# A change to a kernel

A Trainium2 kernel in Tile. Each change is traced through the code before it is run; then its result is given, and at the end why.

## The inputs

From the reference program:

~~~python
D_MODEL = 1024
BATCH = 1
SEQ = 1024
DEPTH = 1
CTX_LEN = 256
GRID_W = 64
D_SSM = D_MODEL
SSM_HEADDIM = 64
SSM_HEADS = D_SSM // SSM_HEADDIM
SSM_GROUPS = 2
D_STATE = 128
D_CONV = 5
CHUNK = 128
D_POOL = D_MODEL
POOL_WINDOWS = (2, 4, 8, 16)
POOL_GROUP = D_POOL // len(POOL_WINDOWS)
D_MIX = D_SSM + D_POOL
D_XBC = D_SSM + 2 * SSM_GROUPS * D_STATE
D_IN_PROJ = D_SSM + D_XBC + 2 * SSM_HEADS + D_POOL
D_FF = 4 * D_MODEL
EPS = 1e-6
IN_SPLITS = (D_SSM, D_SSM + D_XBC, D_SSM + D_XBC + 2 * SSM_HEADS)
kernel_name = "hybrid_ssd_pool_dit_block"
_first_inputs = setup_inputs
_narrow_inputs = setup_inputs
~~~

The reference program's inputs, by name, type and shape:

~~~text
x: float32 [1, 1024, 1024]
c: float32 [1, 1024]
ctx: float32 [1, 256, 1024]
c_ctx: float32 [1024]
w_ada: float32 [1, 1024, 6144]
b_ada: float32 [1, 6144]
pre_mix_g: float32 [1, 1024]
post_mix_g: float32 [1, 1024]
pre_mlp_g: float32 [1, 1024]
post_mlp_g: float32 [1, 1024]
w_in: float32 [1, 1024, 3616]
conv_w: float32 [1, 5, 1536]
conv_b: float32 [1, 1536]
dt_bias: float32 [1, 2, 16]
a_log: float32 [1, 2, 16]
d_skip: float32 [1, 16]
ssm_norm_w: float32 [1, 1024]
pool_w: float32 [1, 4, 256, 256]
pool_scale: float32 [1, 1024]
w_out: float32 [1, 2048, 1024]
w_mlp1: float32 [1, 1024, 4096]
w_mlp2: float32 [1, 4096, 1024]
~~~

## The kernel

This version passes the check below. Parts that the changes do not touch are left out, as marked.

~~~python
from contextlib import ExitStack
import numpy as np
import concourse.bass as bass
import concourse.tile as tile
from concourse import mybir
F32 = mybir.dt.float32
F32R = mybir.dt.float32r
AF = mybir.ActivationFunctionType
ALU = mybir.AluOpType
PSUM = bass.MemoryType.PSUM
DRAM = bass.MemoryType.DRAM
P = 128
KT = 8
T = 1024
TB = 512
TC = 256
NB = T // TB
NCL = T // P
NCC = TC // P
H = 16
GW = 64
GR = T // GW
EPS = 1e-6
WINDOWS = (2, 4, 8, 16)
_VEC = {}
_NV = 0
# ... lines 27 to 32 left out
_MATS = ("ident", "U", "L", "SU", "SL", "ones", "c1024", "c512", "sel")
PX, PB, PC, PZ, PU = 0, 8, 10, 12, 20
def hybrid_block(ctx, tc, A):
    nc = tc.nc
    ve, ac, gp, pe, sy = nc.vector, nc.scalar, nc.gpsimd, nc.tensor, nc.sync
    class Pool:
        def __init__(self, stack, name, bufs, width=TB, nsq=4, **kw):
            kw.setdefault("reuse_waits", "tile")
            self.pool = stack.enter_context(tc.tile_pool(name=name, bufs=bufs, **kw))
            self.width, self.nsq = width, nsq
        def tile(self, *a, **kw):
            return self.pool.tile(*a, **kw)
    def new_pool(stack, name, bufs, **kw):
        return Pool(stack, name, bufs, **kw)
    const = ctx.enter_context(tc.tile_pool(name="const", bufs=1))
    dram = ctx.enter_context(tc.tile_pool(name="dram", bufs=1, space=DRAM))
    psd = ctx.enter_context(tc.tile_pool(name="psd", bufs=3, space=PSUM))
    psy = ctx.enter_context(tc.tile_pool(name="psy", bufs=1, space=PSUM))
    psm = ctx.enter_context(tc.tile_pool(name="psm", bufs=2, space=PSUM))
    poolA = ctx.enter_context(tc.tile_pool(name="poolA", bufs=4))
    wp = ctx.enter_context(tc.tile_pool(name="wp", bufs=2))
    def dense_ps(name):
        return psd.tile([P, TB], F32, tag="d", name=name)
    def pair_ps(name):
        return psm.tile([P, 2, TB], F32, tag="m", name=name)
    def misc_ps(name):
        return pair_ps(name)[:, 0]
    def stt(out, in0, s, in1, op0, op1):
        return ve.scalar_tensor_tensor(out=out, in0=in0, scalar=s, in1=in1, op0=op0, op1=op1)
    def stt_acc(out, a, b, total):
        return ve.scalar_tensor_tensor(out=out, in0=a, scalar=1.0, in1=b, op0=ALU.mult, op1=ALU.mult,
                                accum_out=total)
    def tt(out, a, b, op, eng=ve):
        eng.tensor_tensor(out=out, in0=a, in1=b, op=op)
    def act(out, in_, f, bias=0.0, scale=1.0):
        return ac.activation(out=out, in_=in_, func=f, bias=bias, scale=scale)
    def after(ins, prev):
        tc.add_manual_dep(
            ins.ins, prev.ins.name,
            mybir.DependencyInfo(mybir.DependencyClass.NoSync, mybir.DependencyReason.DATA),
            reason="order")
        return ins
    def ln_exp_tables():
        tc.keep_in_program_order(ac.preload_act_table_set("natural_log_exp_and_others"))
    vec = const.tile([P, _NV], F32, name="vec")
    sy.dma_start(vec, A["vec"])
    mats = const.tile([P, len(_MATS), P], F32, name="mats")
    sy.dma_start(mats, A["mats"])
    eps = const.tile([P, 1], F32, name="eps")
# ... lines 82 to 84 left out
    M = {n: mats[:, i, :] for i, n in enumerate(_MATS)}
    def V(name, i=0, n=None):
        a, b = _VEC[name]
        return vec[:, a + i : (b if n is None else a + i + n)]
    def load_raw(src, k=KT):
        raw = wp.tile([P, KT, P], F32, tag="raw", name="raw")
        sy.dma_start(raw[:, :k], src)
        return raw, k
    last_split = [None]
    def split_raw(raw, k=KT):
        hi = wp.tile([P, KT, P], F32R, tag="whi", name="whi")
        last_split[0] = act(hi[:, :k], raw[:, :k], AF.Copy)
        lo = wp.tile([P, KT, P], F32R, tag="wlo", name="wlo")
        tt(lo[:, :k], raw[:, :k], hi[:, :k].bitcast(F32), ALU.subtract)
        return hi, lo
    W = A["w_in"]
    order = [W[PB], W[PB + 1]] + [W[PX + m] for m in range(8)]
# ... lines 102 to 113 left out
    def fetch_raw(upto):
        while len(raws) < min(upto, len(order)):
            src = order[len(raws)]
            if isinstance(src, tuple):
                raws.append(load_raw(A["pool_w"][src[1]].rearrange("p m k c -> p (m k) c"), 4))
            else:
                raws.append(load_raw(src))
    def fetch(upto):
        while len(loaded) < min(upto, len(order)):
            fetch_raw(len(loaded) + 1)
            loaded.append(split_raw(*raws[len(loaded)]))
    def next_piece(ahead=1):
        i = used[0]
        used[0] += 1
        fetch(i + 1 + ahead)
        return loaded[i]
    last_mm = [None]
    def mm3(out, w, rhs, k0=0, kn=KT, rk0=0, start=True, stop=True, cols=None):
        whi, wlo = w
        rhi, rlo = rhs
        c = slice(None) if cols is None else cols
        for k in range(kn):
            a, b = whi[:, k0 + k, :], wlo[:, k0 + k, :]
            r, s = rhi[:, rk0 + k, c], rlo[:, rk0 + k, c]
            ins = pe.matmul(out, a, r, start=start and k == 0, stop=False)
            first = ins if k == 0 else first
            pe.matmul(out, a, s, start=False, stop=False)
            last_mm[0] = pe.matmul(out, b, r, start=False, stop=stop and k == kn - 1)
        return first
    def split(src, hi, lo):
        act(hi, src, AF.Copy)
        tt(lo, src, hi.bitcast(F32), ALU.subtract)
    class SumSq:
        def __init__(self, n, nk, name, pool):
            self.pair = pair_ps(name)
            self.ps = self.pair[:, 0]
            self.n, self.nk, self.k, self.q, self.pool = n, nk, 0, [], pool
        def tmp(self):
            return self.pool.tile([P, self.pool.width], F32, tag="sq", name="sq", bufs=self.pool.nsq)[:, : self.n]
        def add(self, src, later=False, sq=None):
            sq = self.tmp() if sq is None else sq
            ins = act(sq, src, AF.Square)
            self.q.append(sq)
            if len(self.q) == 4 and not later:
                self.round()
            return ins
        def round(self):
            mms = [pe.matmul(self.ps[32 * g : 32 * g + 32, : self.n], M["ones"][:, :32], self.q[g],
                             start=self.k == 0, stop=self.k + 4 == self.nk) for g in range(4)]
            self.q = []
            self.k += 4
            return mms[0]
        def rstd(self, comb, r=None):
# ... lines 167 to 172 left out
            if r is None:
                r = self.pool.tile([P, self.pool.width], F32, tag="rs_r", name="rs_r", bufs=1)[:, :n]
# ... lines 175 to 180 left out
    def modulated(src, r, G, sh, hi, lo, pool):
        n = src.shape[-1]
        t = pool.tile([P, pool.width], F32, tag="modt", name="modt", bufs=2)[:, :n]
        stt(t, src, G, r, ALU.mult, ALU.mult)
        act(hi, t, AF.Identity, bias=sh)
        return stt(lo, t, sh, hi.bitcast(F32), ALU.add, ALU.subtract)
    ada1 = const.tile([P, 16, 2], F32, name="ada1")
    G1 = const.tile([P, 8, 2], F32, name="G1")
    ada2 = const.tile([P, 32], F32, name="ada2")
    dtb = const.tile([P, 2, H], F32, name="dtb")
    aneg = const.tile([P, 2, H], F32, name="aneg")
    esR = ctx.enter_context(ExitStack())
    hctx = new_pool(esR, "hctx", 1, side="right")
    hc_hi = hctx.tile([P, KT, TC], F32R, name="hc_hi")
    hc_lo = hctx.tile([P, KT, TC], F32R, name="hc_lo")
# ... lines 196 to 198 left out
    cs = stW.tile([P, 8, 32], F32, name="cs")
# ... lines 200 to 202 left out
    xc = stW.tile([P, KT, TC], F32, name="xc")
    sy.dma_start(xc, A["ctxT"])
    wada = []
    for j in range(4):
        for hf in range(2):
            w = stW.tile([P, 4, TB], F32, tag="wada", name="wada", bufs=4)
# ... lines 209 to 216 left out
    def ada_mm(j):
        ps = dense_ps("adaps")
        for k in range(KT):
            g = k % 4
            last = pe.matmul(ps[32 * g : 32 * g + 32, :], cs[:, k, :], wada[2 * j + k // 4][:, k % 4, :],
                             start=k < 4, stop=k >= 4)
        ada_last.append(last)
        row = stW.tile([P, TB], F32, tag="row", name="row", bufs=2)
        act(row, ps, AF.Copy)
        return row
# ... lines 227 to 250 left out
    def ctx_early(j):
        for i in range(2):
            first = mm3(early[i][:, :TC], loaded[i], hc, k0=2 * j, kn=2, rk0=2 * j, start=j == 0, stop=j == 3)
            if i == 0 and j == 0:
                after(first, ada_last[3])
# ... lines 256 to 264 left out
    for b in range(NB):
        x_t = st0.tile([P, KT, TB], F32, name=f"xb{b}")
# ... lines 267 to 273 left out
    h_hi = [poolA.tile([P, KT, TB], F32R, tag="A", name=f"h_hi{b}") for b in range(NB)]
    h_lo = [poolA.tile([P, KT, TB], F32R, tag="A", name=f"h_lo{b}") for b in range(NB)]
    hb = [(h_hi[b], h_lo[b]) for b in range(NB)]
    last_exp, x_done = [None], [None]
    def x_norm():
        for b in range(NB):
# ... lines 280 to 288 left out
            for k in range(KT):
                x_done[0] = modulated(xb[b][:, k, :], r, G1[:, k, 0:1], ada1[:, k, 0:1], h_hi[b][:, k, :],
                          h_lo[b][:, k, :], st0)
                if k % 2:
                    yield
    def step(g, n=1):
        for _ in range(n):
            next(g, None)
# ... lines 297 to 306 left out
    w_l = ssd.tile([P, 2, NCL, H], F32, name="w_l")
    et_l = ssd.tile([P, NCL, 2, H], F32, name="et_l")
    LH = ssd.tile([P, KT, 2, P], F32R, name="LH")
    RH = [ssd.tile([P, TB], F32R, name=f"RH{i}") for i in range(2)]
    NSL = ssd.tile([P, P], F32R, name="NSL")
    NSU = ssd.tile([P, P], F32R, name="NSU")
    Ir = ssd.tile([P, P], F32R, name="Ir")
    w_c = ssd.tile([P, 2, NCC, H], F32, name="w_c")
    et_c = ssd.tile([P, 2, NCC, H], F32, name="et_c")
    s0_d = dram.tile([KT, P, 2, P], F32, name="s0_d")
    rows_d = dram.tile([H, 2, NCL, P], F32, name="rows_d")
    rh_d = dram.tile([H, 2, 2, NCL, P], F32, name="rh_d")
    lh_d = dram.tile([H, 2, NCL, 4, P], F32, name="lh_d")
    yg_d = dram.tile([KT, P, T], F32, name="yg_d")
    def dt_dense(hl, n, out):
        ps = dense_ps("dt_ps")
        for k in range(KT):
            g = k % 4
            o = ps[32 * g : 32 * g + 32, :n]
            pe.matmul(o, wdt[:, k, :], hl[0][:, k, :].bitcast(F32), start=k < 4, stop=False)
        for k in range(KT):
            g = k % 4
            o = ps[32 * g : 32 * g + 32, :n]
            pe.matmul(o, wdt[:, k, :], hl[1][:, k, :].bitcast(F32), start=False, stop=k >= 4)
        act(out, ps[:, :n], AF.Copy)
    def dt_chain(raws, nch, w_o, et_o, lat, pool):
        nn = nch * H
        sh = [P, 2, nch, H]
        def new(name):
            return pool.tile(sh, F32, name=name, tag=name)
        def fl(t):
            return t.rearrange("p a b c -> p (a b c)")
# ... lines 339 to 366 left out
        if lat:
# ... lines 368 to 373 left out
            rows = pool.tile([P, 2, P], F32, name="rows")
            ldt = pool.tile([P, 2, P], F32, name="ldt")
            act(rows, pa[:, 0, : 2 * P].rearrange("p (a b) -> p a b", a=2), AF.Copy)
            act(ldt, pa[:, 1, : 2 * P].rearrange("p (a b) -> p a b", a=2), AF.Copy)
            rsp = pool.tile([P, 2, 2, P], F32R, name="rsp")
            bsp = pool.tile([P, 2, 4, P], F32R, name="bsp")
# ... lines 380 to 406 left out
    def conv_taps(pad, n, i, out, center=None):
        w0, _ = _VEC["conv_w"]
        def wc(j):
            return vec[:, w0 + i * 5 + j : w0 + i * 5 + j + 1]
        if center is None:
            first = ve.tensor_scalar(out=out, in0=pad[:, 2 : 2 + n], scalar1=wc(2), scalar2=V("conv_b", i, 1),
                                     op0=ALU.mult, op1=ALU.add)
            after(first, x_done[0])
        for j in (0, 1, 3, 4):
            stt(out, pad[:, j : j + n], wc(j), out, ALU.mult, ALU.add)
    def conv_center(ps, i, out):
        w0, _ = _VEC["conv_w"]
        act(out, ps, AF.Identity, bias=V("conv_b", i, 1), scale=vec[:, w0 + i * 5 + 2 : w0 + i * 5 + 3])
# ... lines 420 to 423 left out
    wdt = cp.tile([P, KT, 32], F32, name="wdt")
    sy.dma_start(wdt, A["w_dt"])
    padc = cp.tile([P, 10, TC + 4], F32, name="padc")
    ve.memset(padc[:, :, 0:2], 0.0)
    ve.memset(padc[:, :, TC + 2 : TC + 4], 0.0)
    Bc = cp.tile([P, 2, NCC, P], F32, name="Bc")
# ... lines 430 to 438 left out
    dtr_c = cp.tile([P, TC], F32, name="dtr_c")
    dt_dense(hc, TC, dtr_c)
    for _ in xn:
# ... lines 442 to 444 left out
    Btok = ssb.tile([P, 2, NCL, P], F32, name="Btok")
    Cf = ssb.tile([P, 2, T], F32, name="Cf")
    CB = ssb.tile([P, 2, NCL, P], F32, name="CB")
    def ctx_work():
        ch = dt_chain(dtr_c, NCC, w_c, et_c, False, cp)
        fs = {}
        def feat(i):
            f = cp.tile([P, TC], F32, tag="cfeat", name="cfeat", bufs=10)
            conv_taps(padc[:, i], TC, (8, 9, 0, 1, 2, 3, 4, 5, 6, 7)[i], f)
            after(act(f, f, AF.Silu), last_exp[0])
            fs[i] = f
        def flip(i):
# ... lines 457 to 464 left out
            xt = cp.tile([P, TC], F32, tag="cxt", name="cxt", bufs=2)
            act(xt, pt[:, :TC], AF.Copy)
            xw = cp.tile([P, 2, NCC, P], F32, tag="cxw", name="cxw", bufs=3)
# ... lines 468 to 475 left out
        def states(i):
# ... lines 477 to 482 left out
            sf = cp.tile([P, 2, P], F32, tag="csf", name="csf", bufs=2)
# ... lines 484 to 505 left out
    def dense_blocks(w, evict, order_=(0, 1)):
        for b in order_:
            ps = dense_ps("dn")
            mm3(ps, w, hb[b])
            evict(b, ps)
    esL = ctx.enter_context(ExitStack())
    lp = new_pool(esL, "lp", 1)
    padl = [lp.tile([P, T + 4], F32, name=f"padl{i}") for i in range(2)]
# ... lines 514 to 516 left out
    Bf = lp.tile([P, 2, T], F32, name="Bf")
    dtr = lp.tile([P, T], F32, name="dtr_l")
    ind = lp.tile([P, TB], F32, name="ind")
# ... lines 520 to 525 left out
        after(act(t, M[n], AF.Copy, scale=sc), last_exp[0])
# ... lines 527 to 529 left out
    def lat_bc(i, w, blocks, pad):
        out = Bf[:, i] if i < 2 else Cf[:, i - 2]
        def ev(b, ps):
            act(pad[:, 2 + b * TB : 2 + (b + 1) * TB], ps, AF.Copy)
            conv_center(ps, 8 + i, out[:, b * TB : (b + 1) * TB])
        dense_blocks(w, ev, blocks)
    def lat_conv(i, pad):
        out = Bf[:, i] if i < 2 else Cf[:, i - 2]
        conv_taps(pad, T, 8 + i, out, True)
        act(out, out, AF.Silu)
# ... lines 540 to 556 left out
    for _ in lat_dt:
        pass
    for _ in cw:
# ... lines 560 to 581 left out
    pad = xp.tile([P, T + 4], F32, name="padx")
    ve.memset(pad[:, 0:2], 0.0)
    ve.memset(pad[:, T + 2 : T + 4], 0.0)
    def xs_tokens(m, f):
        xt = xp2.tile([P, NCL, P], F32, tag="xst", name="xst")
        xw = xp.tile([P, NCL, 2, P], F32, tag="xw", name="xw")
# ... lines 588 to 602 left out
    def xs_states(m, xw):
        g = m // 4
        S = xp.tile([P, NCL - 1, 2, P], F32, tag="S", name="S")
        S0 = xp2.tile([P, 2, P], F32, tag="S0", name="S0")
        sy.dma_start(S0, s0_d[m])
        for j0 in (0, 4):
            st = pair_ps("st").rearrange("p a (b q) -> p (a b) q", q=256)
# ... lines 610 to 625 left out
    def state_in(S, d, cc):
        j = cc - 1 if d == 0 else NCL - 2 - cc
        return S[0][:, d] if j < 0 else S[1][:, j, d]
    def load_rows(m, b):
        rh = RH[(2 * m + b) % 2]
        bs = slice(4 * b, 4 * b + 4)
        for l in range(2):
            gp.dma_start(rh[l : P : 32, :], rh_d[2 * m : 2 * m + 2, :, l, bs, :].rearrange("h d c t -> (h d) (c t)"))
        E = xp2.tile([P, 2, TB], F32, tag="E", name="E")
        for hh in range(2):
            sy.dma_start(
                E[hh * 64 : (hh + 1) * 64].rearrange("p d (c t) -> p d c t", t=P),
                rows_d[2 * m + hh : 2 * m + hh + 1, :, bs, :].broadcast_to([64, 2, 4, P]),
            )
        return rh, E
    def decays(m, b, rh, D):
        pa = [pair_ps("arg") for _ in range(2)]
        for d, mask in ((0, NSL), (1, NSU)):
            for hh in range(2):
                pe.matmul(pa[hh][:, d], mask, Ir.unsqueeze(1).broadcast_to([P, 4, P]), start=True, stop=False)
        for hh in range(2):
            for d in range(2):
                g = 32 * (2 * hh + d)
                pe.matmul(pa[hh][:, d], LH[g : g + 18, m, b], rh[g : g + 18, :], start=False, stop=True)
        for hh in range(2):
            act(D[:, hh], pa[hh], AF.Exp)
    def mats_y(m, b, D):
        g = m // 4
        tt(D[:, :, 0], D[:, :, 0], D[:, :, 1], ALU.add)
        for hh in range(2):
            tt(D[:, hh, 0], D[:, hh, 0],
               CB[:, g, 4 * b : 4 * b + 4].rearrange("p c t -> p (c t)"), ALU.mult)
    def off_out(m, b, S, E):
        g = m // 4
        po = pair_ps("off")
        for c in range(4):
            cc = b * 4 + c
            for d in range(2):
                pe.matmul(po[:, d, c * P : (c + 1) * P], state_in(S, d, cc), Cf[:, g, cc * P : (cc + 1) * P],
                          start=True, stop=True)
        tt(E, po, E, ALU.mult)
        tt(E[:, 0], E[:, 0], E[:, 1], ALU.add)
    def y_out(m, b, D, E, xt, xsf, zs):
        yp = psy.tile([P, TB], F32, tag="y", name="y")
# ... lines 670 to 680 left out
    crow = xp.tile([P, 1024], F32, name="crow")
    sy.dma_start(crow, A["c_row"].broadcast_to([P, 1024]))
    act(crow, crow, AF.Silu)
    c_d = dram.tile([1, 1024], F32, name="c_d")
    sy.dma_start(c_d, crow[0:1, :])
    def ada_rest(i, wt, crow):
        sy.dma_start(wt, A["w_ada2"][i])
        return stt_acc(wt, wt, crow, ada2[:, i : i + 1])
    pv = None
    for m in range(9):
# ... lines 691 to 695 left out
        if m < 8:
            w = next_piece()
            f = xp2.tile([P, T], F32, tag="xsf", name="xsf")
            def ev(b, ps):
                act(pad[:, 2 + b * TB : 2 + (b + 1) * TB], ps, AF.Copy)
                conv_center(ps, m, f[:, b * TB : (b + 1) * TB])
            dense_blocks(w, ev, (0,))
        if pv is not None:
            D = xp.tile([P, 2, 2, TB], F32, tag="D", name="D")
# ... lines 705 to 710 left out
        if pv is not None:
# ... lines 712 to 714 left out
            for i in range(2 * q, 2 * q + 2):
                ada_rest(i, xp.tile([P, 1024], F32, tag="wa2", name="wa2"), crow)
        if m < 8:
            act(f, f, AF.Silu)
        if pv is not None:
            D = xp.tile([P, 2, 2, TB], F32, tag="D", name="D")
# ... lines 721 to 723 left out
        if m < 8:
            w = next_piece()
            zs = xp2.tile([P, T], F32, tag="zs", name="zs")
# ... lines 727 to 734 left out
        if m < 8:
            S = xs_states(m, xw)
# ... lines 737 to 740 left out
    Gm = const.tile([P, 8], F32, name="Gm")
    G2 = const.tile([P, 8], F32, name="G2")
    Gf = const.tile([P, 8], F32, name="Gf")
# ... lines 744 to 748 left out
    def y_tile(i, name, dt=F32):
        return yq.tile([P, 4, TB], dt, tag=f"y{i}", name=name)
    BG = [(b, g) for b in range(NB) for g in range(2)]
    yn = {}
    d_d = dram.tile([KT, P, T], F32, name="d_d")
    o_d = dram.tile([NB, P, KT, TB], F32, name="o_d")
# ... lines 755 to 762 left out
    edge = up.tile([P, 4, GR + GW], F32, name="edge")
    WM = WINDOWS[-1]
    BOX = GR * GW
# ... lines 766 to 774 left out
        rs = []
# ... lines 776 to 796 left out
    def box_tile(name, l):
        return ux.tile([P, BOX], F32, tag=("ra", "rb")[l % 2], name=name)
    def box_input(gi, w):
# ... lines 800 to 802 left out
        cu_t = cup.tile([P, GR * (GW + WM - 1)], F32, tag="cu", name="cu")
# ... lines 804 to 807 left out
        def ev(b, ps):
            act(cu[:, b * 8 : (b + 1) * 8, h2 : h2 + GW], ps.rearrange("p (a b) -> p a b", b=GW), AF.Copy)
        dense_blocks(w, ev)
        return cu
    def box_diff(gi, m, cu):
# ... lines 813 to 816 left out
        ru_t = up.tile([P, (GR + WM - 1) * GW], F32, tag="ru", name="ru")
# ... lines 818 to 837 left out
        dv = up.tile([P, GR, GW], F32, tag="dv", name="dv")
        ncl = GW // nh
        for hf in range(nh):
            cs_ = slice(hf * ncl, (hf + 1) * ncl)
            src, n = ru[:, :, cs_], GR + wd - 1
            for l in range(lev):
                s_ = 1 << l
                n -= s_
                if l == lev - 1:
                    dst = dv[:, :, cs_]
                else:
                    dst = box_tile("br", l)[:, : n * ncl].rearrange("p (a b) -> p a b", b=ncl)
                tt(dst, src[:, 0:n, :], src[:, s_ : s_ + n, :], ALU.add)
                src = dst
        for a, b in ((0, h2), (GR - h2 + 1, GR)):
            if a < b:
# ... lines 854 to 856 left out
    def out_ssm(m):
        w = next_piece()
        for b in range(NB):
            ps = dense_ps("mixp")
            mm3(ps, w, yn[b, 0], kn=4, stop=False)
            mm3(ps, w, yn[b, 1], k0=4, kn=4, start=False)
            t = sg.tile([P, TB], F32, tag="sg", name="sg")
            act(t, ps, AF.Copy)
            sy.dma_start(o_d[b][:, m], t)
    def pool_mm(gi):
        w = next_piece()
        for b in range(NB):
            dr = dp.tile([P, 2, TB], F32, tag="dr", name="dr")
            sy.dma_start(dr, d_d[2 * gi : 2 * gi + 2, :, b * TB : (b + 1) * TB].rearrange("k p t -> p k t"))
            dh = dp.tile([P, 2, TB], F32R, tag="dh", name="dh")
            dl = dp.tile([P, 2, TB], F32R, tag="dl", name="dl")
            split(dr, dh, dl)
            ps = pair_ps("pw")
            for mm in range(2):
                m = gi * 2 + mm
# ... lines 877 to 880 left out
    yn_steps = y_norm()
    step(yn_steps)
    sy.dma_start(edge.rearrange("p a b -> p (a b)"), A["edge"].broadcast_to([P, 4 * (GR + GW)]))
    box = []
    pm = None
    nu = 0
    for kind, i in units:
        if kind == "u":
            gi = i // 2
            box.append((gi, i, box_input(gi, next_piece())))
            nu += 1
            if nu > 1:
                box_diff(*box.pop(0))
            if nu in (2, 3, 4):
                step(yn_steps, (0, 0, 5, 2, 3)[nu])
            if nu == 3:
                esY.close()
                ux = new_pool(esU, "ux", 1)
        elif kind == "o":
            out_ssm(i)
            if box and nu == 8:
                box_diff(*box.pop(0))
        else:
            if pm is None:
                esK.close()
                esU.close()
                pm = [(poolA.tile([P, KT, TB], F32R, tag="A", name=f"pm_hi{b}"),
                       poolA.tile([P, KT, TB], F32R, tag="A", name=f"pm_lo{b}")) for b in range(NB)]
                esD = ctx.enter_context(ExitStack())
                dp = new_pool(esD, "dp", 2, side="right")
                crow2 = dp.tile([P, 1024], F32, name="crow2", bufs=1)
                sy.dma_start(crow2, c_d.broadcast_to([P, 1024]))
            pool_mm(i)
            for j in range(16 + 2 * i, 18 + 2 * i):
                ada_rest(j, dp.tile([P, 1024], F32, tag="wa2", name="wa2"), crow2)
# ... lines 916 to 920 left out
    poolB = new_pool(ctx, "poolB", 2)
    t3 = new_pool(ctx, "t3", 1)
    zp = new_pool(ctx, "zp", 1)
    esX = ctx.enter_context(ExitStack())
    wx = new_pool(esX, "wx", 1, side="right")
    x1_d = dram.tile([NB, P, KT, TB], F32, name="x1_d")
    hid_d = [dram.tile([P, 8, 4, TB], F32, name=f"hid_d{c}") for c in range(4)]
    def z_tile(i, name, dt=F32):
        return zp.tile([P, KT, TB], dt, tag="Z" + i, name=name)
    def z_op(i):
        return zp.tile([P, 2, 4, TB], F32R, tag="Z" + i, name="hop")
    def a_op():
        return poolA.tile([P, 2, 4, TB], F32R, tag="A", name="hop")
    def split_op(op, src):
        act(op[:, 0], src, AF.Copy)
        tt(op[:, 1], src, op[:, 0].bitcast(F32), ALU.subtract)
    mix = [z_tile("ab"[b], f"mix{b}") for b in range(NB)]
    for b in range(NB):
        for h0 in (0, 2, 4, 6):
            sy.dma_start(mix[b][:, h0 : h0 + 2], o_d[b][:, h0 : h0 + 2])
    xr = []
    for b in range(NB):
        xr.append(poolB.tile([P, KT, TB], F32, tag="B", name="xr"))
# ... lines 944 to 946 left out
    def ada_load(j):
        sy.dma_start(gt[:, 1 + j % 3], A["w_ada2"][24 + j])
    def ada_sum(j):
        wt = gt[:, 1 + j % 3]
        stt_acc(wt, wt, gt[:, 0], ada2[:, 24 + j : 25 + j])
    mix_ssq = [None, None]
    def out_pool(m, blocks):
        w = next_piece()
        for b in blocks:
            ps = dense_ps("mixp")
            mm3(ps, w, pm[b])
            tt(mix[b][:, m], mix[b][:, m], ps, ALU.add)
    def mix_norm(b):
        ssq = mix_ssq[b]
        r = ssq.rstd("c1024")
        yield
        ssq = SumSq(TB, KT, "xms", t3)
        for half in range(2):
            for k in range(4 * half, 4 * half + 4):
# ... lines 966 to 973 left out
        for k in range(KT):
            stt(xr[b][:, k], mix[b][:, k], G2[:, k : k + 1], r, ALU.mult, ALU.mult)
            act(xr[b][:, k], xr[b][:, k], AF.Identity, bias=sh2[:, k : k + 1])
            if k % 4 == 3 and b == 0:
                hop[b, k // 4] = a_op()
                split_op(hop[b, k // 4], xr[b][:, k - 3 : k + 1])
                yield
        if b:
            hop[1, 0] = z_op("b")
            split_op(hop[1, 0], xr[b][:, 0:4])
            yield
            split_op(hop[1, 1], xr[b][:, 4:8])
    hop = {}
    def step_(g, n=1):
        for _ in range(n):
            if g is not None:
                next(g, None)
    for j in range(2):
        ada_load(j)
    for m in (0, 1):
        out_pool(m, (0, 1))
    mix_ssq[0] = SumSq(TB, KT, "mms", t3)
    for m in range(2, 8):
        out_pool(m, (0,))
        for k in (0, 1) if m == 2 else (m - 1,):
            mix_ssq[0].add(mix[0][:, k])
        ada_sum(m - 2)
        ada_load(m)
    n0 = mix_norm(0)
    mix_ssq[1] = SumSq(TB, KT, "mms", t3)
    for m in range(2, 8):
        out_pool(m, (1,))
        if m == 2:
            mix_ssq[0].add(mix[0][:, 7])
            ada_sum(6)
            ada_sum(7)
        step(n0, (0, 0, 1, 2, 1, 2, 0, 0)[m])
        if m == 6:
            for _ in n0:
# ... lines 1013 to 1020 left out
    ORDER = (1, 2, 6, 5, 7, 3, 4)
    BLK = {1: 0, 2: 1, 3: 2, 5: 3, 6: 4, 7: 5, 4: 6}
    def wload(src):
        if wraw:
            r1 = wp.tile([P, KT, P], F32, tag="raw", name="raw")
        else:
            r1 = wx.tile([P, KT, P], F32, tag="raw2", name="raw2", bufs=2)
        sy.dma_start(r1, src[0])
        r2 = wx.tile([P, KT, P], F32, tag="raw2", name="raw2", bufs=2)
        sy.dma_start(r2, src[1])
        return r1, r2
    def wsplit(i, src):
        if i < 3:
            o = wx.tile([P, 2, 4, P], F32R, tag="wx", name="wop", bufs=3)
        else:
            o = wp.tile([P, 2, 4, P], F32R, tag=("whi", "wlo")[(i - 3) % 2], name="wop")
        split_op(o, src)
        return o
    def wgen(raw, out):
        r1, r2 = raw
        a11, a12, a21, a22 = r1[:, 0:4], r1[:, 4:8], r2[:, 0:4], r2[:, 4:8]
        s2 = t3.tile([P, 4, P], F32, tag="s2", name="s2")
        tt(a21, a11, a21, ALU.subtract)
        tt(s2, a22, a21, ALU.subtract)
        out[1] = wsplit(0, a11)
        yield
        tt(a11, a11, s2, ALU.add)
        out[2] = wsplit(1, a12)
        yield
        tt(a12, a12, s2, ALU.subtract)
        out[6] = wsplit(2, s2)
        yield
        out[5] = wsplit(3, a11)
        yield
        out[7] = wsplit(4, a21)
        yield
        out[3] = wsplit(5, a12)
        yield
        out[4] = wsplit(6, a22)
        yield
    S1 = [(c, j) for c in range(4) for j in range(4)][3:]
    S2 = [(c, o) for c in range(4) for o in range(4)][:-2]
    srcs = [(A["w_mlp1"][8 * c + j], A["w_mlp1"][8 * c + 4 + j]) for c, j in S1]
    srcs += [(A["w_mlp2"][c, o], A["w_mlp2"][c, o + 4]) for c, o in S2]
    wraw, wops, at = [], [], [0]
    def wraw_upto(n):
        while len(wraw) < min(n, len(srcs)):
            wraw.append(wload(srcs[len(wraw)]))
    def next_gen():
        i = len(wops)
        if i == len(srcs):
            return None
        wraw_upto(i + 1)
        wops.append({})
        return wgen(wraw[i], wops[i])
    def mm_op(ps, w, h, start):
        for k in range(4):
            a, b_ = w[:, 0, k], w[:, 1, k]
            r, s = h[:, 0, k], h[:, 1, k]
            pe.matmul(ps, a, r, start=start and k == 0, stop=False, skip_group_check=not start)
            pe.matmul(ps, a, s, start=False, stop=False, skip_group_check=not start)
            pe.matmul(ps, b_, r, start=False, stop=k == 3, skip_group_check=not start)
    def s_pair(w, ops, evac, beside):
        x = dense_ps("sx")
        yw = pair_ps("syw")
        y, v = yw[:, 0], yw[:, 1]
        bank = {1: x, 6: x, 7: x, 4: x, 5: y, 3: y, 2: v}
        gen = next_gen()
        for p in ORDER:
            mm_op(bank[p], w[p], ops[p], p in (1, 5, 2))
            evac(p, bank[p])
            step_(gen)
            beside(p)
            if p == 1:
                wraw_upto(len(wops) + 1)
    def mm_plain(w, b):
        ps = dense_ps("m1")
        for kh in range(2):
            o = hop[b, kh]
            mm3(ps, w, (o[:, 0], o[:, 1]), k0=4 * kh, kn=4, start=kh == 0, stop=kh == 1)
        return ps
    def relu2(out, ps):
        act(out, ps, AF.Relu)
        act(out, out, AF.Square)
    hd = z_tile("a", "hid0")
    n1 = mix_norm(1)
    hop5 = a_op()
    hop[1, 1] = a_op()
    held = []
    for i in range(6):
        held.append((i, mm_plain(next_piece(), 0)))
        step(n1)
        if i:
            relu2(hd[:, held[0][0]], held[0][1])
            held.pop(0)
    for _ in n1:
        pass
    relu2(hd[:, 5], held[0][1])
    for p in range(3):
        gp.dma_start(hid_d[0][:, 0:2, p], hd[:, 2 * p : 2 * p + 2])
    h0, h1 = xr
    lo4, hi4 = slice(0, 4), slice(4, 8)
    wraw_upto(1)
    gen0 = next_gen()
    step_(gen0)
    def hm_sums():
        tt(h0[:, lo4], h1[:, lo4], h0[:, lo4], ALU.subtract)
        split_op(hop5, h0[:, lo4])
        yield
        tt(h1[:, lo4], h1[:, hi4], h1[:, lo4], ALU.subtract)
        yield
        tt(h1[:, hi4], h1[:, hi4], h0[:, lo4], ALU.subtract)
        yield
        tt(h0[:, hi4], h0[:, hi4], h1[:, hi4], ALU.subtract)
        yield
    hs = hm_sums()
    stg = z_tile("c", "stg")
    def t_sums(b11, b12, b21, b22, t):
        tt(t[:, 0], b12, b11, ALU.subtract)
        tt(t[:, 2], b22, b12, ALU.subtract)
        tt(t[:, 1], b22, t[:, 0], ALU.subtract)
        tt(t[:, 3], b21, t[:, 1], ALU.subtract)
    for p in range(3):
        for i in range(2):
            ps = mm_plain(next_piece(), 1)
            step_(hs)
            relu2(stg[:, (7, 0)[i]], ps)
        if p == 1:
            step_(gen0, 2)
        t_sums(hd[:, 2 * p], stg[:, 7], hd[:, 2 * p + 1], stg[:, 0], stg[:, 1:5])
        gp.dma_start(hid_d[0][:, 2:7, p], stg[:, 0:5])
    hops = {1: hop[0, 0], 2: hop[0, 1], 3: hop[1, 1], 5: hop5}
    hops[6] = z_op("b")
    split_op(hops[6], h1[:, hi4])
    step_(gen0, 4)
    wraw_upto(2)
    hops[7] = z_op("a")
    split_op(hops[7], h1[:, lo4])
    hops[4] = z_op("c")
    split_op(hops[4], h0[:, hi4])
    late = [None]
    def hidden(c, j):
        st = poolB.tile([P, KT, TB], F32, tag="B", name="stage")
        keep = {}
        def snap(ps):
            t = t3.tile([P, TB], F32, tag="sq", name="snap", bufs=4)
            act(t, ps, AF.Copy)
            return t
        def sq(k):
            act(st[:, k], st[:, k], AF.Relu)
            act(st[:, k], st[:, k], AF.Square)
        def evac(p, ps):
            if p in (1, 6, 5):
                keep[p] = snap(ps)
            elif p == 2:
                tt(st[:, 0], keep[1], ps, ALU.add)
                sq(0)
            elif p == 7:
                tt(st[:, 2], keep[5], ps, ALU.add)
                sq(2)
            elif p == 3:
                tt(st[:, 7], keep[6], ps, ALU.add)
                sq(7)
            else:
                relu2(st[:, 1], ps)
        def finish():
            t_sums(st[:, 0], st[:, 7], st[:, 1], st[:, 2], st[:, 3:7])
            n = 8 if c == 3 else 7
            gp.dma_start(hid_d[c][:, 0:n, j], st[:, 0:n])
        return evac, finish
    slots = {}
    def refill(c, p):
        o = a_op() if p in (1, 2, 5, 3) else z_op({6: "b", 7: "a", 4: "c"}[p])
        load_op(o, c, BLK[p])
        slots[p] = o
    def load_op(o, c, blk):
        for k in range(4):
            s = t3.tile([P, TB], F32, tag="sq", name="hraw", bufs=4)
            sy.dma_start(s, hid_d[c][:, blk, k])
            act(o[:, 0, k], s, AF.Copy)
            tt(o[:, 1, k], s, o[:, 0, k].bitcast(F32), ALU.subtract)
    done = None
    for i, (c, j) in enumerate(S1):
        evac, finish = hidden(c, j)
        prev_done = done
        last = i == len(S1) - 1
        def beside(p):
            if p == 1 and prev_done:
                prev_done()
            if last and p not in (3, 4):
                refill(0, p)
        s_pair(wops[i], hops, evac, beside)
        done = finish
    done()
    refill(0, 3)
    refill(0, 4)
    acc = [poolB.tile([P, KT, TB], F32, tag="B", name=f"acc{b}") for b in range(NB)]
    def add_up(t, ps, first):
        if first:
            act(t, ps, AF.Copy)
        else:
            tt(t, t, ps, ALU.add)
    for i, (c, o) in enumerate(S2):
        a11, a12, a21, a22 = (acc[b][:, m] for m in (o, o + 4) for b in range(NB))
        def evac(p, ps):
            t = {1: a11, 2: a11, 6: a12, 3: a12, 7: a22, 5: a22, 4: a21}[p]
            add_up(t, ps, c == 0 and p in (1, 6, 5, 4))
        ops = dict(slots)
        def beside(p):
            if o == 3:
                refill(c + 1, p)
        s_pair(wops[len(S1) + i], ops, evac, beside)
    esX.close()
    fin = new_pool(ctx, "fin", 1, side="right")
    x1 = [fin.tile([P, KT, TB], F32, tag="x1", name="x1"), None]
    sy.dma_start(x1[0], x1_d[0])
    b12 = z_op("c")
    fops = {(0, 0): slots[1], (0, 1): slots[2], (1, 0): b12, (1, 1): slots[3]}
    wq = [zp.tile([P, 2, 2, KT, P], F32R, tag="Z" + i, name="wq") for i in "ba"]
    MO = (0, 4, 1, 5, 2, 6, 3, 7)
    def final(b, cols):
        n = cols.stop - cols.start
        ssq = SumSq(n, KT, "fms", t3)
        def finished(m):
            ssq.add(acc[b][:, m, cols])
            act(acc[b][:, m, cols], acc[b][:, m, cols], AF.Copy, scale=Gf[:, m : m + 1])
        for i, m in enumerate(MO[4:]):
            w = wq[i // 2][:, i % 2]
            if b == 0:
                raw, _ = load_raw(A["w_mlp2"][3, m])
                act(w[:, 0], raw, AF.Copy)
                tt(w[:, 1], raw, w[:, 0].bitcast(F32), ALU.subtract)
            ps = dense_ps("m2")[:, :n]
            for kh in range(2):
                op = fops[b, kh]
                mm3(ps, (w[:, 0], w[:, 1]), (op[:, 0], op[:, 1]), k0=4 * kh, kn=4, start=kh == 0,
                    stop=kh == 1, cols=cols)
            if i < 2:
                finished(MO[2 * i])
                finished(MO[2 * i + 1])
            tt(acc[b][:, m, cols], acc[b][:, m, cols], ps, ALU.add)
            yield
            if i == 1:
                finished(MO[4])
                finished(MO[5])
            if i > 1:
                finished(m)
        r = ssq.rstd("c1024")
        for h0 in range(0, KT, 2):
            ks = slice(h0, h0 + 2)
            a = acc[b][:, ks, cols]
            tt(a, a, r.unsqueeze(1).broadcast_to([P, 2, n]), ALU.mult)
            tt(a, a, x1[b][:, ks, cols], ALU.add)
            sy.dma_start(A["out"][b][:, ks, cols], a)
            yield
    parts = [final(0, slice(0, TB)), final(1, slice(0, 256)), final(1, slice(256, 512))]
    step(parts[0], 2)
    load_op(b12, 3, 7)
    step(parts[0], 2)
    x1[1] = poolA.tile([P, KT, TB], F32, tag="A", name="x1")
    sy.dma_start(x1[1], x1_d[1])
    for prev_p, p in zip(parts, parts[1:]):
        for m in range(4):
            step(p)
            step(prev_p)
    for _ in parts[2]:
        pass
def _pieces(w):
    k, n = w.shape
    return np.ascontiguousarray(w.reshape(k // P, P, n // P, P).transpose(2, 1, 0, 3))
def _cols(v):
    return np.ascontiguousarray(v.reshape(-1, P).T)
# ... lines 1293 to 1342 left out
def kernel(**inputs):
# ... lines 1344 to 1347 left out
    aps = {
        k: nc.dram_tensor("in_" + k, v.shape, mybir.dt.from_np(v.dtype), kind="ExternalInput").ap()
        for k, v in a.items()
    }
    aps["out"] = nc.dram_tensor("out_0", (NB, P, KT, TB), F32, kind="ExternalOutput").ap()
# ... lines 1353 to 1358 left out
~~~

## The check

Each version is built for the chip and then run in the instruction-level simulator with its race detector on. The run must end, and the outputs must be finite and agree with the reference within bounds. A version can fail by a data race, a semaphore race, a deadlock, NaN or inf, wrong values, a read of memory that it has not written, or a refusal by the build. The simulator fills memory that was never written with NaN and refuses most reads of bytes that still belong to an earlier tile. Tile gives a tile its slot at its first write; tiles of one tag take their slots in the order in which the code first writes them, while other ready work may be reordered; a deadlock over slots is found when the kernel is built. The race detector takes semaphore waits and drains, with what follows from them, as order. Queue order serves between TensorE's matmuls and transposes, except in the row-tile case below; on another engine it does not order a compute instruction's write after an earlier compute instruction's read, whatever the distance. It also counts as data races, when nothing orders them, two engines on one PSUM bank and 32-partition quadrant, reads included; two matmuls from different row tiles of one tiling mode into one bank and quadrant; and two Pool instructions in which different Q7 cores both read or both write the same 16 partitions, the cores being counted from each operand's start partition. A wait on an engine's compute instruction covers its earlier compute instructions. Most reads of SBUF or PSUM bytes last written under another tensor's name are refused, padding included.

## Change 1, to the kernel above

~~~diff
--- before.py
+++ after.py
@@ -1021,58 +1021,69 @@
     ORDER = (1, 2, 6, 5, 7, 3, 4)
     BLK = {1: 0, 2: 1, 3: 2, 5: 3, 6: 4, 7: 5, 4: 6}
     def wload(src):
-        if wraw:
-            r1 = wp.tile([P, KT, P], F32, tag="raw", name="raw")
-        else:
-            r1 = wx.tile([P, KT, P], F32, tag="raw2", name="raw2", bufs=2)
-        sy.dma_start(r1, src[0])
-        r2 = wx.tile([P, KT, P], F32, tag="raw2", name="raw2", bufs=2)
-        sy.dma_start(r2, src[1])
-        return r1, r2
-    def wsplit(i, src):
+        rs = []
+        for i in range(2):
+            if len(wraw) % 2:
+                rs.append(wp.tile([P, KT, P], F32, tag="raw", name="raw"))
+            else:
+                rs.append(wx.tile([P, KT, P], F32, tag="raw2", name="raw2", bufs=2))
+            sy.dma_start(rs[i], src[i])
+        return rs
+    nsplit = [0]
+    def wsplit(src):
+        i = nsplit[0] % 7
+        nsplit[0] += 1
         if i < 3:
             o = wx.tile([P, 2, 4, P], F32R, tag="wx", name="wop", bufs=3)
         else:
             o = wp.tile([P, 2, 4, P], F32R, tag=("whi", "wlo")[(i - 3) % 2], name="wop")
         split_op(o, src)
         return o
-    def wgen(raw, out):
-        r1, r2 = raw
+    def wgen(i):
+        r1, r2 = wraw[i]
+        out = wops[i]
         a11, a12, a21, a22 = r1[:, 0:4], r1[:, 4:8], r2[:, 0:4], r2[:, 4:8]
-        s2 = t3.tile([P, 4, P], F32, tag="s2", name="s2")
+        out[1] = wsplit(a11)
         tt(a21, a11, a21, ALU.subtract)
+        s2 = t3.tile([P, 4, P], F32, tag=("s2", "rs_r")[i % 2], name="s2")
         tt(s2, a22, a21, ALU.subtract)
-        out[1] = wsplit(0, a11)
         yield
         tt(a11, a11, s2, ALU.add)
-        out[2] = wsplit(1, a12)
+        out[2] = wsplit(a12)
         yield
         tt(a12, a12, s2, ALU.subtract)
-        out[6] = wsplit(2, s2)
-        yield
-        out[5] = wsplit(3, a11)
-        yield
-        out[7] = wsplit(4, a21)
-        yield
-        out[3] = wsplit(5, a12)
-        yield
-        out[4] = wsplit(6, a22)
+        out[6] = wsplit(s2)
+        yield
+        out[5] = wsplit(a11)
+        yield
+        out[7] = wsplit(a21)
+        yield
+        out[3] = wsplit(a12)
+        yield
+        out[4] = wsplit(a22)
         yield
     S1 = [(c, j) for c in range(4) for j in range(4)][3:]
     S2 = [(c, o) for c in range(4) for o in range(4)][:-2]
     srcs = [(A["w_mlp1"][8 * c + j], A["w_mlp1"][8 * c + 4 + j]) for c, j in S1]
     srcs += [(A["w_mlp2"][c, o], A["w_mlp2"][c, o + 4]) for c, o in S2]
-    wraw, wops, at = [], [], [0]
+    groups = [(0, 1)] + [(i,) for i in range(2, 11)] + [(i, i + 1) for i in range(11, len(srcs), 2)]
+    seq = [(i, p) for gr in groups for p in ORDER for i in gr]
+    wraw, wops, wg, at = [], {}, {}, [0]
     def wraw_upto(n):
         while len(wraw) < min(n, len(srcs)):
             wraw.append(wload(srcs[len(wraw)]))
-    def next_gen():
-        i = len(wops)
-        if i == len(srcs):
-            return None
-        wraw_upto(i + 1)
-        wops.append({})
-        return wgen(wraw[i], wops[i])
+    def next_op():
+        if at[0] == len(seq):
+            return
+        i, p = seq[at[0]]
+        at[0] += 1
+        if p == 1:
+            wraw_upto(i + 1)
+            wops[i] = {}
+            wg[i] = wgen(i)
+        next(wg[i], None)
+        if p == 4:
+            wraw_upto(i + 3)
     def mm_op(ps, w, h, start):
         for k in range(4):
             a, b_ = w[:, 0, k], w[:, 1, k]
@@ -1080,19 +1091,19 @@
             pe.matmul(ps, a, r, start=start and k == 0, stop=False, skip_group_check=not start)
             pe.matmul(ps, a, s, start=False, stop=False, skip_group_check=not start)
             pe.matmul(ps, b_, r, start=False, stop=k == 3, skip_group_check=not start)
-    def s_pair(w, ops, evac, beside):
-        x = dense_ps("sx")
-        yw = pair_ps("syw")
-        y, v = yw[:, 0], yw[:, 1]
-        bank = {1: x, 6: x, 7: x, 4: x, 5: y, 3: y, 2: v}
-        gen = next_gen()
+    def s_group(gr, ops, evacs, beside):
+        bank = {}
+        for i in gr:
+            x = dense_ps("sx")
+            yw = pair_ps("syw")
+            y, v = yw[:, 0], yw[:, 1]
+            bank[i] = {1: x, 6: x, 7: x, 4: x, 5: y, 3: y, 2: v}
         for p in ORDER:
-            mm_op(bank[p], w[p], ops[p], p in (1, 5, 2))
-            evac(p, bank[p])
-            step_(gen)
-            beside(p)
-            if p == 1:
-                wraw_upto(len(wops) + 1)
+            for i, evac in zip(gr, evacs):
+                mm_op(bank[i][p], wops[i].pop(p), ops[p], p in (1, 5, 2))
+                evac(p, bank[i][p])
+                next_op()
+                beside(p, i == gr[-1])
     def mm_plain(w, b):
         ps = dense_ps("m1")
         for kh in range(2):
@@ -1121,8 +1132,7 @@
     h0, h1 = xr
     lo4, hi4 = slice(0, 4), slice(4, 8)
     wraw_upto(1)
-    gen0 = next_gen()
-    step_(gen0)
+    next_op()
     def hm_sums():
         tt(h0[:, lo4], h1[:, lo4], h0[:, lo4], ALU.subtract)
         split_op(hop5, h0[:, lo4])
@@ -1146,24 +1156,31 @@
             step_(hs)
             relu2(stg[:, (7, 0)[i]], ps)
         if p == 1:
-            step_(gen0, 2)
+            fetch(len(order))
+            wraw_upto(2)
+            for _ in range(2):
+                next_op()
         t_sums(hd[:, 2 * p], stg[:, 7], hd[:, 2 * p + 1], stg[:, 0], stg[:, 1:5])
         gp.dma_start(hid_d[0][:, 2:7, p], stg[:, 0:5])
     hops = {1: hop[0, 0], 2: hop[0, 1], 3: hop[1, 1], 5: hop5}
     hops[6] = z_op("b")
     split_op(hops[6], h1[:, hi4])
-    step_(gen0, 4)
-    wraw_upto(2)
+    next_op()
+    next_op()
+    hops[4] = z_op("c")
+    split_op(hops[4], h0[:, hi4])
     hops[7] = z_op("a")
     split_op(hops[7], h1[:, lo4])
-    hops[4] = z_op("c")
-    split_op(hops[4], h0[:, hi4])
-    late = [None]
-    def hidden(c, j):
+    next_op()
+    next_op()
+    def hidden(c, j, apart):
         st = poolB.tile([P, KT, TB], F32, tag="B", name="stage")
         keep = {}
-        def snap(ps):
-            t = t3.tile([P, TB], F32, tag="sq", name="snap", bufs=4)
+        def snap(p, ps):
+            if p == 1 and apart:
+                t = t3.tile([P, TB], F32, tag="sq", name="snap", bufs=4)
+            else:
+                t = st[:, {1: 0, 6: 7, 5: 2}[p]]
             act(t, ps, AF.Copy)
             return t
         def sq(k):
@@ -1171,7 +1188,7 @@
             act(st[:, k], st[:, k], AF.Square)
         def evac(p, ps):
             if p in (1, 6, 5):
-                keep[p] = snap(ps)
+                keep[p] = snap(p, ps)
             elif p == 2:
                 tt(st[:, 0], keep[1], ps, ALU.add)
                 sq(0)
@@ -1188,48 +1205,79 @@
             n = 8 if c == 3 else 7
             gp.dma_start(hid_d[c][:, 0:n, j], st[:, 0:n])
         return evac, finish
-    slots = {}
-    def refill(c, p):
-        o = a_op() if p in (1, 2, 5, 3) else z_op({6: "b", 7: "a", 4: "c"}[p])
-        load_op(o, c, BLK[p])
-        slots[p] = o
-    def load_op(o, c, blk):
+    slots, queue = {}, []
+    def op_pieces(o, c, blk):
         for k in range(4):
             s = t3.tile([P, TB], F32, tag="sq", name="hraw", bufs=4)
             sy.dma_start(s, hid_d[c][:, blk, k])
+            queue.append((o, k, s))
+    def convert(n):
+        for o, k, s in queue[:n]:
             act(o[:, 0, k], s, AF.Copy)
             tt(o[:, 1, k], s, o[:, 0, k].bitcast(F32), ALU.subtract)
-    done = None
-    for i, (c, j) in enumerate(S1):
-        evac, finish = hidden(c, j)
-        prev_done = done
-        last = i == len(S1) - 1
-        def beside(p):
-            if p == 1 and prev_done:
-                prev_done()
-            if last and p not in (3, 4):
-                refill(0, p)
-        s_pair(wops[i], hops, evac, beside)
-        done = finish
-    done()
-    refill(0, 3)
-    refill(0, 4)
+        del queue[:n]
+    class Refill:
+        def __init__(self):
+            self.ready, self.n, self.todo, self.fresh = [], 0, 0, set()
+        def start(self, c):
+            assert not (self.ready or queue or self.todo)
+            self.c, self.todo = c, 7
+        def __call__(self, p, freed):
+            if queue:
+                convert(2 if self.n % 2 == 0 else 1)
+                self.n += 1
+            if self.todo and freed:
+                self.ready.append(p)
+                self.fresh.discard(p)
+                self.todo -= 1
+            if self.ready and not queue:
+                p = self.ready.pop(0)
+                o = a_op() if p in (1, 2, 5, 3) else z_op({6: "b", 7: "a", 4: "c"}[p])
+                op_pieces(o, self.c, BLK[p])
+                slots[p] = o
+                self.fresh.add(p)
+    refill = Refill()
+    done = []
+    for gr in groups:
+        if gr[0] >= len(S1):
+            break
+        hid = [hidden(*S1[i], i == 0 or len(gr) == 2 and i == gr[1]) for i in gr]
+        first, ends = list(done), [h[1] for h in hid]
+        done = ends
+        if gr[-1] == len(S1) - 1:
+            refill.start(0)
+        def beside(p, last):
+            if first:
+                first.pop(0)()
+            if p == 4 and len(ends) == 2:
+                ends.pop(0)()
+            refill(p, last)
+        s_group(gr, hops, [h[0] for h in hid], beside)
+    for d in done:
+        d()
     acc = [poolB.tile([P, KT, TB], F32, tag="B", name=f"acc{b}") for b in range(NB)]
     def add_up(t, ps, first):
         if first:
             act(t, ps, AF.Copy)
         else:
             tt(t, t, ps, ALU.add)
-    for i, (c, o) in enumerate(S2):
+    def adder(c, o):
         a11, a12, a21, a22 = (acc[b][:, m] for m in (o, o + 4) for b in range(NB))
         def evac(p, ps):
             t = {1: a11, 2: a11, 6: a12, 3: a12, 7: a22, 5: a22, 4: a21}[p]
             add_up(t, ps, c == 0 and p in (1, 6, 5, 4))
-        ops = dict(slots)
-        def beside(p):
-            if o == 3:
-                refill(c + 1, p)
-        s_pair(wops[len(S1) + i], ops, evac, beside)
+        return evac
+    class Slots:
+        def __getitem__(self, p):
+            assert p in refill.fresh and not any(slots[p] is q[0] for q in queue)
+            return slots[p]
+    for gr in groups:
+        if gr[0] < len(S1):
+            continue
+        c, o = S2[gr[0] - len(S1)]
+        if o == 2:
+            refill.start(c + 1)
+        s_group(gr, Slots(), [adder(*S2[i - len(S1)]) for i in gr], refill)
     esX.close()
     fin = new_pool(ctx, "fin", 1, side="right")
     x1 = [fin.tile([P, KT, TB], F32, tag="x1", name="x1"), None]
@@ -1274,8 +1322,11 @@
             sy.dma_start(A["out"][b][:, ks, cols], a)
             yield
     parts = [final(0, slice(0, TB)), final(1, slice(0, 256)), final(1, slice(256, 512))]
-    step(parts[0], 2)
-    load_op(b12, 3, 7)
+    op_pieces(b12, 3, 7)
+    step(parts[0], 1)
+    convert(2)
+    step(parts[0], 1)
+    convert(2)
     step(parts[0], 2)
     x1[1] = poolA.tile([P, KT, TB], F32, tag="A", name="x1")
     sy.dma_start(x1[1], x1_d[1])
~~~

### Trace

1. The diff, hunk by hunk.
- `wload`: both raws of an even source use `raw2` (wx, 2 slots), both raws of an odd source use `raw` (wp, 2 slots). `wsplit` picks its slot from `nsplit % 7`. In `wgen` the split of `a11` moves first, and `s2` alternates tags `s2` and `rs_r` (t3).
- `groups`, `seq` and `next_op` interleave two generators and load raws up to `i + 3` at `p == 4`.
- `s_group`: one `psd` tile and one `psm` pair per member.
- Prologue: `next_op` calls, `fetch(len(order))`, `hops[4]` before `hops[7]`.
- `hidden`: snapshots go into `st` or `sq`. `Refill` puts raw pieces in `sq` (4 slots) and converts them later, with build-time asserts.
- Tail: `op_pieces(b12, 3, 7)` with two `convert(2)`, three `step` calls.

2. Counts. S1 has 13 entries, S2 has 14, `srcs` has 27. The groups are (0,1), singles 2 to 10, then (11,12) to (25,26). The test `gr[0] >= len(S1)` breaks at (13,14), so S1 ends on (11,12). S2 pairs start at o = 0 or 2; the last is (c=3, o=0,1). `refill.start(c + 1)` runs for c = 0, 1, 2. The indices fit.

3. Lead of the weight operands. The prologue makes 1 + 2 + 2 + 2 = 7 `next_op` calls. Consumption order in `s_group` (p outer, i inner) equals `seq`, so product n is followed by the split of operand n+7. `nsplit % 7` maps to wx, wx, wx, whi, wlo, whi, wlo. Operand n+7 has the tag of operand n, and each tag rotates in step, so it takes the slot freed by matmul n, which was just issued. `wops[i].pop(p)` always finds its key. Splits 3 and 4 (whi, wlo) follow the `p` loop, with one of two slots still held by the last piece, whose `mm_plain` is already issued. No cycle arises here.

4. Raw slots. Source 0 uses `raw2`; source 1 uses `raw`, after `fetch(len(order))` has split every remaining piece. Does that fetch overrun `whi`? At p == 1 four pieces of this loop are used, and `ahead=1` has split the fifth. The fetch splits the sixth into the slot of the fourth, whose matmuls are issued. This holds if `order` ends there; `order` is partly left out. At (0,4), `wraw_upto(3)` follows `next(wg[0])`, so the load of source 2 waits on the last reader of raw 0, already issued. At (1,4) source 3 replaces source 1. At (10,4), `wraw_upto(13)` loads 12 over 10, and 11 was loaded at (9,4). At (11,4) and (12,4), 13 and 14 are loaded. Each load follows its predecessor's last read.

5. `s2` tags. A pair has one even and one odd member, so each has its own slot. `s2` [P,4,P] is 2048 bytes, the size of `rs_r` [P,512]. `bufs=1` equals the pool's 1. Source 1's `s2` is written at p == 1 of the prologue, after `for _ in n1: pass` has issued every reader of `r`. The last odd source, 25, is read before `final` calls `rstd`. Values: `out[1]` is split from `a11` before `tt(a11, a11, s2, ALU.add)`, and the arithmetic is unchanged.

6. PSUM. A pair holds 2 of 3 `psd` slots and both `psm` pairs. The next group's first writes of `v` (p=2) and `y` (p=5) follow the prior evacuations, which need only work issued earlier. Every accumulation chain keeps its own bank, so `start` at p in (1,5,2) clears no other group's bits.

7. Stage tiles (`B`, 2 slots). `xr[0]` and `xr[1]` are last read by the `hops` splits, before group (0,1). `keep[1]`, `keep[6]`, `keep[5]` sit in columns 0, 7, 2 and are added in place into those same columns.
- Group (0,1): st0 finishes at p=4 of member 0; at p=4 of member 1 `len(ends)` is 1, so st1 stays in `done`, which is the same list.
- Single 2 writes its `st` at p=1 into st0's slot, freed by a store already issued. `beside` then finishes st1.
- Pair (11,12): st11 takes st9's slot. st10 is finished in the first `beside`, and st12 is first written at p=2.
- `acc[0]` is written at p=1 and takes st11's slot; `acc[1]` is written at p=6, after `for d in done: d()`.

8. Refill timing. In a pair, call 2t−1 has `last` False and call 2t True. Call 2 frees p=1 and loads four pieces. Calls 3, 4, 5 convert 2, 1, 2 (one remains at call 5), and `n` goes 0 to 3. Call 5 loads p=2. From n=3 the counts are 1, 2, 1, so the queue empties at call 8; from n=6 it is 2, 1, rest. Each operand takes three calls. Loads fall at calls 2, 5, 8, 11, 14, 17, 20 for p = 1, 2, 6, 5, 7, 3, 4, which are freed at 2, 4, 6, 8, 10, 12, 14. Conversions end at 5, 8, 11, 14, 17, 20, 23. In the next pair p=7 is first used after call 22, p=3 after 24, p=4 after 26. The `Slots` assert holds. During the o == 2 pair, each p is discarded only after its last use. At the next `start` (call 28) everything is empty.

9. Is hidden data read before it is written? The S1 refill reads `hid_d[0]`, complete since source 0. `refill.start(3)` comes long after st12's store, which with `n = 8` also covers block 7 for `b12`.

10. `sq` slots, 4 in number, in pair (11,12). Allocation order: the snapshot of member 12 (evac at p=1, before call 2), then four `hraw` tiles at call 2. That is five tiles for four slots. Does the fourth piece deadlock?
- It needs a freed slot. The snapshot is released by `tt(st[:, 0], keep[1], ps, ALU.add)` at (p=2, member 12), issued before call 4.
- That add needs matmul (2,12), its weights and st10's store, none of which depend on `hraw`.
- Pieces 0 and 1 are converted at call 3 into an `A` slot freed by matmul (1,12), and they release slots too.
- Piece 3 is converted at call 5.
- Later sync loads (raw 13 was issued at consumption of product index 6 of the pair) are not needed to free a slot for the waiting load.

No cycle forms.

11. Destination slots. `A` tiles `hop[0,0]`, `hop[0,1]`, `hop5`, `hop[1,1]` are refilled in the order 1, 2, 5, 3, each after its predecessor's last matmul. Zb, Za and Zc follow 6, 7, 4 likewise. `hops[4]` takes Zc after `stg`'s final store, which is issued before it.

12. Tail. `op_pieces(b12, 3, 7)` takes all four `sq` slots. Step 1 of `final(0)` calls `finished` twice, and each `ssq.add` takes an `sq` tile. In program order these Squares precede `convert(2)` on ScalarE, and only the conversions free slots. Is this a cycle? Slots are given at first write, and other ready work may be reordered. The conversion writes `b12` (Zc), freed by the last p=4 matmul, and reads loaded pieces, so it is ready while the Squares lack a slot.
- `convert(2)` frees two slots, which go to Squares 1 and 2.
- Squares 3 and 4 wait for the second `convert(2)`, also ready; the fourth add then issues `round()`.
- Same-tag first writes stay in order. The `Zc` tag has no competing writer.

The steps of `parts[0]` total four, as before.

13. Space. `wx` keeps `raw2` × 2 and `wx` × 3; t3 gains no tag. Nothing grows.

14. Weighing. Asserts, values and indices close. The riskiest place is step 12, where six `sq` tiles contend before the first conversion; it is closed by `act(o[:, 0, k], s, AF.Copy)` depending only on the loaded piece and the freed Zc slot. The pool's `reuse_waits="tile"` setting is not described, and the Trainium skill does not say how it acts; a build deadlock is the remaining risk. The forecast is a pass.

Verdict before the run: it passes the check (chance of passing: 62 in 100).

### Result

The version passed the check. It also gave the right result on a Trainium2 chip.

## Why change 1 passed

A near version deadlocked:

~~~text
DeadlockException: Deadlock detected!
Tile raw2_6482 (needed by I-6483, InstDMACopy from kernel.py::1030) is waiting for a slot of tag 'raw2' (without tag= or offset=, a tile's tag is its name) of pool 'wx' (bufs=2); all of that tag's slots are held by raw2_6326, raw2_6328.
Tile raw_6716 (needed by I-6717, InstDMACopy from kernel.py::1028) is waiting for a slot of tag 'raw' (without tag= or offset=, a tile's tag is its name) of pool 'wp' (bufs=2); all of that tag's slots are held by raw_6480, raw_6696.
If the tiles on a line above must be live at the same time, raise bufs= for their tag or give some of them another tag.
[cut]
~~~

From that version to this one:

~~~diff
--- before.py
+++ after.py
@@ -1022,12 +1022,12 @@
     BLK = {1: 0, 2: 1, 3: 2, 5: 3, 6: 4, 7: 5, 4: 6}
     def wload(src):
-        if wraw:
-            r1 = wp.tile([P, KT, P], F32, tag="raw", name="raw")
-        else:
-            r1 = wx.tile([P, KT, P], F32, tag="raw2", name="raw2", bufs=2)
-        sy.dma_start(r1, src[0])
-        r2 = wx.tile([P, KT, P], F32, tag="raw2", name="raw2", bufs=2)
-        sy.dma_start(r2, src[1])
-        return r1, r2
+        rs = []
+        for i in range(2):
+            if len(wraw) % 2:
+                rs.append(wp.tile([P, KT, P], F32, tag="raw", name="raw"))
+            else:
+                rs.append(wx.tile([P, KT, P], F32, tag="raw2", name="raw2", bufs=2))
+            sy.dma_start(rs[i], src[i])
+        return rs
     nsplit = [0]
     def wsplit(src):
@@ -1157,4 +1157,5 @@
             relu2(stg[:, (7, 0)[i]], ps)
         if p == 1:
+            fetch(len(order))
             wraw_upto(2)
             for _ in range(2):
@@ -1218,6 +1219,7 @@
     class Refill:
         def __init__(self):
-            self.ready, self.n, self.todo = [], 0, 0
+            self.ready, self.n, self.todo, self.fresh = [], 0, 0, set()
         def start(self, c):
+            assert not (self.ready or queue or self.todo)
             self.c, self.todo = c, 7
         def __call__(self, p, freed):
@@ -1227,4 +1229,5 @@
             if self.todo and freed:
                 self.ready.append(p)
+                self.fresh.discard(p)
                 self.todo -= 1
             if self.ready and not queue:
@@ -1233,4 +1236,5 @@
                 op_pieces(o, self.c, BLK[p])
                 slots[p] = o
+                self.fresh.add(p)
     refill = Refill()
     done = []
@@ -1266,4 +1270,5 @@
     class Slots:
         def __getitem__(self, p):
+            assert p in refill.fresh and not any(slots[p] is q[0] for q in queue)
             return slots[p]
     for gr in groups:
~~~

Group (0,1) interleaves two `wgen` generators, so four raw tiles are live at once. Both tags, `raw2` and `raw`, have 2 slots. The rule that decides the case is in the message: tiles that must be live together cannot outnumber their tag's `bufs`.

In the near version `wload` put both raws of source 0 in `raw2`, then source 1's `r2` in `raw2` as well. That makes three tiles for two slots. A source-0 slot is freed no earlier than (0,3), index 10 of `seq`, where `wsplit(a12)` reads `r1` for the last time. Source 1's `r2` is read at (1,1), index 1, and its `s2` feeds (1,6), index 5. By `nsplit % 7` the splits of index 5 and index 10 both use tag `whi`, whose tiles are first written in code order, so (0,3) cannot go ahead of (1,6). Line 1030 of the near version is `sy.dma_start(r2, src[1])`, so this is the first line of the message: `raw2_6482` waiting on `raw2_6326` and `raw2_6328`.

The same `wload` stands in the passing kernel. There `step_(gen0, 4)` finished source 0 before `wraw_upto(2)`.

`if len(wraw) % 2:` now gives each member of a pair a whole tag. Source 1 then fills both `raw` slots. `fetch(len(order))` first loads and splits any remaining piece, so that piece does not queue behind source 1, whose last readers are issued after the loop. The version without that line was not run. The second message line, `raw_6716` waiting behind `raw_6480` and `raw_6696`, is likely a consequence of the stall. The chip run confirms the result separately from the simulator.

The trace in hindsight. The forecast was right. Step 4 decided it: one tag per source, each load after its predecessor's last read, and `fetch(len(order))` first. It rested partly on the left-out `order` and said so.

Step 10 is false in "raw 13 was issued at consumption of product index 6 of the pair". Source 13 is loaded by `next_op` at (11,4), index 12 of that pair in `seq`; with a lead of 7 this follows product index 5. Step 7 is too broad in placing `keep[1]` in column 0: members 0, 1 and 12 are `apart`, so their p=1 snapshot is an `sq` tile, as step 10 says for member 12.

Step 12 rested on Tile reordering the conversions ahead of the waiting Squares, and step 14 left `reuse_waits="tile"` open; the build and run settle both. Step 14 ranked the tail riskiest, while the near version broke at the raw slots.

To carry over. When two operand generators are interleaved, count per tag the source tiles live at once against `bufs`, and check that the last reader of each held tile is not issued behind work that needs the waiting tile.
